# A change to a kernel

A Trainium2 kernel in Tile for eight cores. Each change is traced through the code before it is run; then its result is given, and at the end why.

## The inputs

From the reference program:

~~~python
D_MODEL = 1024
BATCH = 1
SEQ = 1024
DEPTH = 1
CHUNK = 64
Q_BLOCK = 128
SB_HEADS = 8
SB_HEAD_DIM = 64
SB_WIDTH = SB_HEADS * SB_HEAD_DIM
DA_HEADS = 4
DA_HEAD_DIM = 64
DA_V_DIM = 2 * DA_HEAD_DIM
DA_QK_WIDTH = DA_HEADS * 2 * DA_HEAD_DIM
DA_V_WIDTH = DA_HEADS * DA_V_DIM
D_FF = 2816
N_SUB = 3
EPS = 1e-6
NEG = -1e30
IN_SIZES = (SB_WIDTH, SB_WIDTH, SB_WIDTH, DA_QK_WIDTH, DA_QK_WIDTH, DA_V_WIDTH, D_MODEL, D_MODEL)
IN_WIDTH = sum(IN_SIZES)
IN_SPLITS = tuple(int(v) for v in np.cumsum(IN_SIZES)[:-1])
kernel_name = "hybrid_stickbreak_diffattn_macaron_block"
_drawn_inputs = setup_float32
def setup_float32(seed: int = 0) -> dict:
    key = jax.random.key(0)
    ks = jax.random.split(key, 24)
    f32 = jnp.float32
    def dense(k, shape, fan_in):
        return jax.random.normal(k, shape, f32) * fan_in ** -0.5
    L, D, F = DEPTH, D_MODEL, D_FF
    return {
        "x": jax.random.normal(ks[0], (BATCH, SEQ, D), f32),
        "c": jax.random.normal(ks[1], (BATCH, D), f32),
        "w_ada": dense(ks[2], (L, D, N_SUB * 3 * D), D),
        "b_ada": 0.01 * jax.random.normal(ks[3], (L, N_SUB * 3 * D), f32),
        "norm_pre": 1.0 + 0.05 * jax.random.normal(ks[4], (L, N_SUB, D), f32),
        "norm_post": 1.0 + 0.05 * jax.random.normal(ks[5], (L, N_SUB, D), f32),
        "ffn1_w_gate": dense(ks[6], (L, D, F), D),
        "ffn1_w_up": dense(ks[7], (L, D, F), D),
        "ffn1_w_down": dense(ks[8], (L, F, D), F),
        "w_in": dense(ks[9], (L, D, IN_WIDTH), D),
        "da_lambda_q1": 0.1 * jax.random.normal(ks[10], (L, DA_HEAD_DIM), f32),
        "da_lambda_k1": 0.1 * jax.random.normal(ks[11], (L, DA_HEAD_DIM), f32),
        "da_lambda_q2": 0.1 * jax.random.normal(ks[12], (L, DA_HEAD_DIM), f32),
        "da_lambda_k2": 0.1 * jax.random.normal(ks[13], (L, DA_HEAD_DIM), f32),
        "da_subln": 1.0 + 0.05 * jax.random.normal(ks[14], (L, DA_V_DIM), f32),
        "w_branch_sb": dense(ks[15], (L, SB_WIDTH, D), SB_WIDTH),
        "w_branch_da": dense(ks[16], (L, DA_V_WIDTH, D), DA_V_WIDTH),
        "w_out": dense(ks[17], (L, D, D), D),
        "ffn2_w_gate": dense(ks[18], (L, D, F), D),
        "ffn2_w_up": dense(ks[19], (L, D, F), D),
        "ffn2_w_down": dense(ks[20], (L, F, D), F),
    }
def setup_float32(seed=0):
    import zlib
    import numpy as np
    out = dict(_drawn_inputs(seed))
    spreads = {}
    factors = {'b_ada': 3.752,
     'da_lambda_q1': 198.08,
     'da_subln': 3.326,
     'da_lambda_q2': 40.2,
     'da_lambda_k2': 8.0}
    for name, (base, spread) in spreads.items():
        noise = np.random.default_rng([zlib.crc32(name.encode()), seed]).standard_normal(out[name].shape)
        drawn = base * np.exp(spread * noise) if base else spread * noise
        out[name] = __import__('jax').numpy.asarray(drawn.astype(out[name].dtype))
    for name, factor in factors.items():
        out[name] = (out[name] * factor).astype(out[name].dtype)
    return out
def setup_inputs():
    return {k: jnp.asarray(v).astype(jnp.bfloat16) for k, v in setup_float32(0).items()}
~~~

## The kernel

This version passes the check below. Parts that the changes do not touch are left out, as marked.

~~~python
from contextlib import ExitStack
from concourse import mybir
import concourse.bass as bass
from concourse.masks import make_identity
bf = mybir.dt.bfloat16
f32 = mybir.dt.float32
i32 = mybir.dt.int32
A = mybir.AluOpType
AF = mybir.ActivationFunctionType
AX = mybir.AxisListType
EIGHT = ("core_a", "core_b", "hbm")
EPS = 1e-6
CH = [(0, 512), (512, 512)]
MT = [(0, 128), (128, 128), (256, 96)]
NC = 2
TL = [64, 64]
PARTS = [[(0, 64)], [(0, 32), (32, 32)]]
MM = 0.27
def input_shard_spec():
    return {
        "c": (None, EIGHT),
        "w_ada": (None, EIGHT, None),
        "ffn1_w_gate": (None, None, EIGHT),
        "ffn1_w_up": (None, None, EIGHT),
        "ffn1_w_down": (None, EIGHT, None),
        "ffn2_w_gate": (None, None, EIGHT),
        "ffn2_w_up": (None, None, EIGHT),
        "ffn2_w_down": (None, EIGHT, None),
    }
class Weaver:
    def __init__(self):
        self.now = 0.0
        self.tasks = []
        self.events = {}
    def spawn(self, prio, gen, at=0.0):
        self.tasks.append([at, prio, len(self.tasks), gen, None])
    def fire(self, name, delay=0.0):
        self.events[name] = self.now + delay
    def run(self):
        while self.tasks:
            for t in self.tasks:
                if t[4] is not None and t[4] in self.events:
                    t[0] = max(t[0], self.events[t[4]])
                    t[4] = None
            free = [t for t in self.tasks if t[4] is None]
            assert free, [t[4] for t in self.tasks]
            first = min(t[0] for t in free)
            self.now = max(self.now, first)
            t = min((t for t in free if t[0] <= self.now), key=lambda t: (t[1], t[2]))
            try:
                y = next(t[3])
            except StopIteration:
                self.tasks.remove(t)
                continue
            if isinstance(y, str):
                t[4] = y
            else:
                self.now += y[0]
                t[0] = self.now + y[1]
def kernel(tc, ins, outs):
    nc = tc.nc
    fin = [[nc.dram_tensor(f"fin{c}_{h}", [8 * tn, 1024], bf) for h, (_, tn) in enumerate(PARTS[c])] for c in range(NC)]
    wv_ = Weaver()
    fire = wv_.fire
    E = mybir.EngineType
    es = ExitStack()
    with es:
        es.enter_context(tc.manual_schedule(engines={E.PE, E.Activation, E.DVE, E.Pool, E.SP}))
        keep = es.enter_context(tc.sbuf_pool(name="keep", bufs=1))
        tmp = es.enter_context(tc.sbuf_pool(name="tmp", bufs=1))
        ps_mm = es.enter_context(tc.psum_pool(name="ps_mm", bufs=2))
        ps_sc = es.enter_context(tc.psum_pool(name="ps_sc", bufs=2))
        ps_ex = es.enter_context(tc.psum_pool(name="ps_ex", bufs=1))
        ps_sm = es.enter_context(tc.psum_pool(name="ps_sm", bufs=1))
        def sm_tile(shape, dt=f32):
            return ps_sm.tile(list(shape), dt, name="smt", tag="sm")
        def mm_tile(shape=(128, 512), dt=f32):
            return ps_mm.tile(list(shape), dt, name="mmt", tag="mm")
        def ex_tile(shape=(128, 512), dt=f32):
            return ps_ex.tile(list(shape), dt, name="ext", tag="ex")
        def sc_tile(shape=(128, 1024), dt=f32):
            return ps_sc.tile(list(shape), dt, name="sct", tag="sc")
        W = [keep.tile([128, 8, CH[c][1]], bf, name=f"W{c}") for c in range(NC)]
        Z = [keep.tile([128, 8, CH[c][1]], bf, name=f"Z{c}") for c in range(NC)]
        Y = [keep.tile([128, 8, 2 * TL[c]], bf, name=f"Y{c}") for c in range(NC)]
        YS = [keep.tile([128, 8, 2 * TL[c]], bf, name=f"YS{c}") for c in range(NC)]
        U1s = [keep.tile([128, 8, TL[c]], bf, name=f"U1s{c}") for c in range(NC)]
        U2s = [keep.tile([128, 8, TL[c]], bf, name=f"U2s{c}") for c in range(NC)]
        hT = [keep.tile([128, 8, TL[c]], f32, name=f"hT{c}") for c in range(NC)]
        md0s = keep.tile([128, 16], f32, name="md0s")
        md0 = keep.tile([128, 8, 16], f32, name="md0")
        md1s = keep.tile([128, 56], f32, name="md1s")
        md1 = keep.tile([128, 8, 56], f32, name="md1")
# ... lines 94 to 100 left out
        sems = list(cc.sems)
        def send(dst, src, **kw):
            s = sems.pop()
            inc = cc.remote_dma_broadcast_einops(dst, src, remote_sem=s, **kw)
            cc.wait_inc(s, inc, acquire=[dst])
        last = {}
        def mm(*a, **k):
            last["pe"] = nc.tensor.matmul(*a, **k)
            return last["pe"]
        def load(out, in_, gate=None):
            d = nc.sync.dma_start(out=out, in_=in_)
            if gate is not None:
                tc.add_manual_dep(
                    d.ins,
                    gate.ins.name,
                    mybir.DependencyInfo(mybir.DependencyClass.Sync, mybir.DependencyReason.DATA),
                    reason="bulk load behind the exchanges",
                )
        p1 = tc.sbuf_pool(name="p1", bufs=1)
        p1p = p1.__enter__()
        wada0 = p1p.tile([128, 2048], bf, name="wada0")
        wada1 = p1p.tile([128, 7168], bf, name="wada1")
        rows = p1p.tile([128, 128], bf, name="rows")
        half = keep.tile([128, 1], f32, name="half")
# ... lines 125 to 131 left out
        xt = [p1p.tile([128, 2, 1024], bf, name=f"xt{i}") for i in range(4)]
        xs = [xt[i // 2][:, i % 2, :] for i in range(8)]
        def load_x(i):
            load(xt[i][:], ins["x"][0, 256 * i : 256 * i + 256, :].rearrange("(a p) f -> p a f", p=128))
        load_x(0)
        load_x(1)
        def ffn_tiles(n):
            wg = keep.tile([128, 8, 352], bf, name=f"wg{n}", tag="wg")
            wu = keep.tile([128, 8, 352], bf, name=f"wu{n}", tag="wu")
            wd = keep.tile([128, 3, 1024], bf, name=f"wd{n}", tag="wd")
            return wg, wu, wd
        def load_ffn(n, w, i, gate=None):
            if i < 2:
                v = ins[f"ffn{n}_w_{'gate' if i == 0 else 'up'}"][0].rearrange("(k p) f -> p k f", p=128)
                load(w[i][:], v, gate)
            else:
                d = ins[f"ffn{n}_w_down"][0]
                load(w[2][:, 0:2, :], d[0:256, :].rearrange("(k p) f -> p k f", p=128), gate)
                load(w[2][0:96, 2, :], d[256:352, :], gate)
# ... lines 151 to 155 left out
        warm = keep.tile([128, 1], f32, name="warm")
        nc.scalar.activation(warm[:], half[:], AF.Tanh)
        ident = keep.tile([128, 128], bf, name="ident")
        make_identity(nc, ident[:])
        def rsqrt(out, x, n):
            t = tmp.tile([128, n], f32, name="rs_t", tag=f"rs_t{n}", bufs=2)
            nc.vector.tensor_scalar(out.bitcast(i32), x.bitcast(i32), -0.5, 1597463007.0, A.mult, A.add)
            for _ in range(2):
                nc.vector.tensor_tensor(t[:], out, out, A.mult)
                nc.vector.scalar_tensor_tensor(t[:], t[:], -0.5, x, A.mult, A.mult)
                nc.vector.scalar_tensor_tensor(out, t[:], 1.5, out, A.add, A.mult)
        prow = mm_tile((128, 128), bf)
        nc.tensor.transpose(prow[:], rows[:], ident[:])
        cols = keep.tile([128, 128], f32, name="cols")
        nc.vector.tensor_copy(cols[:], prow[:])
        cs = keep.tile([128, 1], f32, name="cs")
        csb = keep.tile([128, 1], bf, name="csb")
        nc.scalar.activation(cs[:], cols[:, 120:121], AF.Tanh, scale=0.5)
        nc.vector.scalar_tensor_tensor(cs[:], cs[:], 1.0, cols[:, 120:121], A.add, A.mult)
        nc.vector.tensor_scalar(csb[:], cs[:], 0.5, None, A.mult)
        pm = ex_tile((128, 16))
        for j in range(16):
# ... lines 178 to 184 left out
        def warm_pe(n):
            p = sm_tile((128, 512))
            for _ in range(n):
                nc.tensor.matmul(p[:], ident[:], wada0[:, 0:512], start=True, stop=True)
        xsq = [p1p.tile([128, 1024], bf, name=f"xsq{j}") for j in range(2)]
        rsx = []
        pt_turn = [0]
        def pt_tile():
            pt_turn[0] += 1
            if pt_turn[0] % 2:
                return mm_tile((128, 512), bf)
            return sc_tile((128, 512), bf)
        def x_squares(h):
            ms = keep.tile([128, 4], f32, name=f"ms{h}")
            rs = keep.tile([128, 4], f32, name=f"rs{h}")
            for i in range(4):
                x_ = xs[4 * h + i]
                if h or i % 2 == 0:
                    nc.scalar.activation(xsq[0][:], x_, AF.Square, scale=1.0 / 32, accum_out=ms[:, i : i + 1])
                else:
                    nc.vector.tensor_tensor_reduce(xsq[1][:], x_, x_, 1.0 / 1024, 0.0, A.mult, A.add, ms[:, i : i + 1])
            nc.vector.tensor_scalar(ms[:], ms[:], EPS, None, A.add)
            rsqrt(rs[:], ms[:], 4)
            for i in range(4):
                x_ = xs[4 * h + i]
                if h:
                    nc.gpsimd.tensor_scalar(x_, x_, rs[:, i : i + 1], None, A.mult)
                elif i == 2:
                    nc.scalar.activation(x_, x_, AF.Copy, scale=rs[:, i : i + 1])
                else:
                    nc.vector.tensor_scalar(x_, x_, rs[:, i : i + 1], None, A.mult)
        def x_transposes(h, fp):
            for f in (2 * fp, 2 * fp + 1):
                pt = pt_tile()
                for i in range(4):
                    nc.tensor.transpose(
                        pt[:, 128 * i : 128 * i + 128], xs[4 * h + i][:, 128 * f : 128 * f + 128], ident[:]
                    )
                if f % 2:
                    nc.scalar.activation(
                        W[h][:, f, :], pt[:], AF.Identity, scale=a0[:, f : f + 1], bias=s0[:, f : f + 1]
                    )
                else:
                    nc.vector.tensor_scalar(W[h][:, f, :], pt[:], a0[:, f : f + 1], s0[:, f : f + 1], A.mult, A.add)
        warm_pe(10)
        x_squares(0)
        red0 = keep.tile([128, 16], f32, name="red0")
        nc.vector.tensor_reduce(red0[:], md0[:].rearrange("p r v -> p v r"), AX.X, A.add)
        a0 = keep.tile([128, 8], f32, name="a0")
        s0 = keep.tile([128, 8], f32, name="s0")
        nc.vector.tensor_tensor(s0[:], red0[:, 0:8], cols[:, 0:8], A.add)
        nc.vector.tensor_tensor(a0[:], red0[:, 8:16], cols[:, 8:16], A.add)
        nc.vector.scalar_tensor_tensor(a0[:], a0[:], 1.0, cols[:, 72:80], A.add, A.mult)
        for fp in range(4):
            x_transposes(0, fp)
        onesD = keep.tile([128, 128], bf, name="onesD")
        onesV = keep.tile([128, 128], bf, name="onesV")
        negm = keep.tile([128, 128], bf, name="negm")
        tab = keep.tile([128, 8, 4], f32, name="tab")
        sel = keep.tile([128, 4], f32, name="sel")
        B = keep.tile([128, 1024], f32, name="B")
        lqk = keep.tile([128, 4, 64], bf, name="lqk")
        subln = keep.tile([128, 1], bf, name="subln")
        coef = keep.tile([128, 1], f32, name="coef")
        sub = keep.tile([128, 1], f32, name="sub")
        def prep1():
            x_squares(1)
            yield 0.0, 11.0
            for fp in range(4):
                x_transposes(1, fp)
                yield 0.6, 0.5
            fire("W1")
        xo = p1p.tile([128, 1024], bf, name="xo")
        wq = keep.tile([128, 8, 128], bf, name="wq")
        wk = keep.tile([128, 8, 128], bf, name="wk")
        wv = keep.tile([128, 8, 192], bf, name="wv")
        wga = keep.tile([128, 8, 1024], bf, name="wga", tag="wga")
        wgd = keep.tile([128, 8, 1024], bf, name="wgd")
        win = ins["w_in"][0].rearrange("(k p) n -> p k n", p=128)
        D = {}
        def loads():
            yield 0.0, 1.0
            for c in range(NC):
                load(
                    xo[c * TL[c] : (c + 1) * TL[c], :],
                    ins["x"][0, bass.ds(pid * TL[c] + CH[c][0], TL[c]), :],
                    last["pe"],
                )
            fire("xo", 4.0)
            for h in range(4):
                load(wada1[:, 1792 * h : 1792 * h + 1792], ins["w_ada"][0, :, 2048 + 1792 * h : 3840 + 1792 * h], last["pe"])
                yield 0.0, 1.6
            fire("wada1", 2.5)
            for dst, off in (
                (wk[:, :, 0:64], o64 + 512),
                (wk[:, :, 64:128], o64 + 2048),
                (wq[:, :, 0:64], o64),
                (wq[:, :, 64:128], o64 + 1536),
                (wv[:, :, 0:64], o64 + 1024),
            ):
                load(dst, win[:, :, bass.ds(off, 64)], last["pe"])
                yield 0.0, 1.8
            load(wv[:, :, 64:192], win[:, :, bass.ds(o128 + 2560, 128)], last["pe"])
            yield 0.0, 1.8
            for t, off in ((wga, 3072), (wgd, 4096)):
                for k in range(0, 8, 2):
                    load(t[:, k : k + 2, :], win[:, k : k + 2, off : off + 1024], last["pe"])
                    yield 0.0, 1.9
            yield "p2"
            for n, w in (("w_branch_sb", D["wsb"]), ("w_branch_da", D["wda"])):
                for k in range(0, 4, 2):
                    load(w[:, k : k + 2], ins[n][0].rearrange("(k p) f -> p k f", p=128)[:, k : k + 2], last["pe"])
                    yield 0.0, 1.9
            yield "ffn11"
            D["w2"] = ffn_tiles(2)
            for i in range(3):
                load_ffn(2, D["w2"], i, last["pe"])
                yield 0.0, 2.5
            fire("w2", 2.0)
            yield "gA1"
            D["wo"] = keep.tile([128, 8, 1024], bf, name="wo", tag="wga")
            for k in range(0, 8, 2):
                load(
                    D["wo"][:, k : k + 2],
                    ins["w_out"][0].rearrange("(k p) f -> p k f", p=128)[:, k : k + 2],
                    last["pe"],
                )
            fire("wo", 4.0)
        def consts():
            nc.vector.memset(onesD[:], 1.0 / 1024)
            nc.vector.memset(onesV[:], 1.0 / 128)
            for j, n in enumerate(("da_lambda_q1", "da_lambda_k1", "da_lambda_q2", "da_lambda_k2")):
                nc.gpsimd.dma_start(out=lqk[:, j, :], in_=ins[n][0:1, :].to_broadcast([128, 64]))
            nc.gpsimd.dma_start(out=subln[:], in_=ins["da_subln"][0].rearrange("(p o) -> p o", o=1))
            yield 0.0, 0.0
            nc.gpsimd.memset(negm[:], 0.0)
            nc.gpsimd.affine_select(
                out=negm[:], in_=negm[:], compare_op=A.is_gt, fill=-1e30, base=0, pattern=[[1, 128]], channel_multiplier=-1
            )
            for r in range(8):
                nc.gpsimd.memset(tab[:, r, 0:1], -8.0 * 2.0 ** (-2.0 * (r // 2 + 1)))
                nc.gpsimd.memset(tab[:, r, 1:2], float(r % 2))
                nc.gpsimd.memset(tab[:, r, 2:3], float(1 - r % 2))
            nc.gpsimd.memset(tab[:, :, 3:4], 0.0)
            nc.gpsimd.iota(B[:].bitcast(i32), pattern=[[1, 1024]], base=-896, channel_multiplier=-1)
            yield 0.0, 6.0
            vpid = nc.vector.partition_id()
            nc.vector.tensor_copy(sel[:], tab[:, bass.ds(vpid, 1), :].rearrange("p o f -> p (o f)"))
            nc.scalar.activation(B[:], B[:].bitcast(i32), AF.Abs)
            yield 0.0, 1.5
            nc.vector.tensor_scalar(B[:], B[:], sel[:, 0:1], None, A.mult)
            nc.vector.memset(B[0:64, 960:1024], -8e30)
            lt = keep.tile([128, 64], f32, name="lt")
            ls = keep.tile([128, 2], f32, name="ls")
            for j in range(2):
                nc.vector.tensor_tensor_reduce(
                    lt[:], lqk[:, 2 * j, :], lqk[:, 2 * j + 1, :], 1.0, 0.0, A.mult, A.add, ls[:, j : j + 1]
                )
            yield 0.0, 1.0
            le = keep.tile([128, 2], f32, name="le")
            nc.scalar.activation(le[:], ls[:], AF.Exp)
            lam = keep.tile([128, 1], f32, name="lam")
            nc.vector.tensor_tensor(lam[:], le[:, 0:1], le[:, 1:2], A.subtract)
            nc.vector.tensor_scalar(lam[:], lam[:], 0.2, sel[:, 1:2], A.add, A.mult)
            nc.vector.tensor_tensor(coef[:], sel[:, 2:3], lam[:], A.subtract)
            nc.vector.tensor_scalar(sub[:], subln[:], 0.8, None, A.mult)
            fire("consts", 0.5)
        def own():
            yield "xo"
            px = ex_tile((128, 8, 128), bf)
            for f in range(8):
                nc.tensor.transpose(px[:, f, :], xo[:, 128 * f : 128 * f + 128], ident[:])
            for c in range(NC):
                nc.vector.tensor_copy(hT[c][:], px[:, :, c * TL[c] : (c + 1) * TL[c]])
            yield 0.7, 0.0
        G, av, sv = [], [a0], [s0[:]]
        def modul():
            yield "xo"
            yield "wada1"
            pm1 = ex_tile((128, 56))
            for j in range(56):
                mm(pm1[:, j : j + 1], wada1[:, 128 * j : 128 * j + 128], csb[:], start=True, stop=True)
            nc.vector.tensor_copy(md1s[:], pm1[:])
            send(md1[:], md1s[:], repeat="R p v -> S p R v")
            yield 3.0, 4.0
            mdb = keep.tile([128, 56], f32, name="mdb")
            nc.vector.tensor_reduce(mdb[:], md1[:].rearrange("p r v -> p v r"), AX.X, A.add)
            nc.vector.tensor_tensor(mdb[:], mdb[:], cols[:, 16:72], A.add)
            def vec(v):
                return mdb[:, 8 * (v - 2) : 8 * (v - 2) + 8]
            for i in range(3):
                g = keep.tile([128, 8], f32, name=f"G{i}")
                nc.vector.scalar_tensor_tensor(
                    g[:], vec(3 * i + 2), 0.5, cols[:, 96 + 8 * i : 104 + 8 * i], A.mult, A.mult
                )
                G.append(g)
            for i in (1, 2):
                a = keep.tile([128, 8], f32, name=f"a{i}")
                nc.vector.scalar_tensor_tensor(
                    a[:], vec(3 * i + 1), 1.0, cols[:, 72 + 8 * i : 80 + 8 * i], A.add, A.mult
                )
                av.append(a)
                sv.append(vec(3 * i))
            fire("mod", 2.0)
        def swap():
            yield "W1"
            yield "mod"
            p1.__exit__(None, None, None)
            p2 = es.enter_context(tc.sbuf_pool(name="p2", bufs=1, reuse_waits="tile"))
            D["p2"] = p2
            D["wsb"] = p2.tile([128, 4, 1024], bf, name="wsb")
            D["wda"] = p2.tile([128, 4, 1024], bf, name="wda")
            D["QT"] = p2.tile([128, 1024], bf, name="QT")
            D["KT"] = p2.tile([128, 1024], bf, name="KT")
            D["V"] = p2.tile([128, 8, 256], bf, name="V")
            fire("p2")
        def bc8(v, n):
            return v.rearrange("p (f o) -> p f o", o=1).to_broadcast([128, 8, n])
        def bct(v, n, m=8):
            return v.rearrange("p (o t) -> p o t", o=1).to_broadcast([128, m, n])
        def ffn(n, c, rhs, need, parts, dst):
            for e in need:
                yield e
            wg, wu, wd = w1 if n == 1 else D["w2"]
            T = CH[c][1]
            hs = []
            for m0, m in MT:
                pg = mm_tile()
                for k in range(8):
                    mm(pg[0:m, 0:T], wg[:, k, m0 : m0 + m], rhs(k), start=k == 0, stop=k == 7)
                th = tmp.tile([128, T], f32, name="th", bufs=2)
                nc.scalar.activation(th[0:m], pg[0:m, 0:T], AF.Tanh, scale=0.5)
                nc.vector.scalar_tensor_tensor(th[0:m], th[0:m], 1.0, pg[0:m, 0:T], A.add, A.mult)
                yield 8 * MM, 0.0
                pu = mm_tile()
                for k in range(8):
                    mm(pu[0:m, 0:T], wu[:, k, m0 : m0 + m], rhs(k), start=k == 0, stop=k == 7)
                hh = tmp.tile([128, T], bf, name="hh", bufs=3)
                nc.vector.scalar_tensor_tensor(hh[0:m], th[0:m], 0.5, pu[0:m, 0:T], A.mult, A.mult)
                hs.append(hh)
                yield 8 * MM, 0.0
            tn = parts[0][1]
            nb = 512 // (8 * tn)
            S = keep.tile([128, len(parts), 8, 8, tn], bf, name="S", tag="S")
            for h, (lo, _) in enumerate(parts):
                for f0 in range(0, 8, nb):
                    odd = (f0 // nb) % 2
                    pd = (mm_tile if odd else sc_tile)((128, nb, 8, tn))
                    for b in range(nb):
                        f = f0 + b
                        for k, (m0, m) in enumerate(MT):
                            mm(
                                pd[:, b],
                                wd[0:m, k, 128 * f : 128 * f + 128],
                                hs[k][0:m].rearrange("p (s t) -> p s t", s=8)[:, :, lo : lo + tn],
                                start=k == 0,
                                stop=k == 2,
                            )
                    o = S[:, h, :, f0 : f0 + nb, :]
                    src = pd[:].rearrange("p b s t -> p s b t")
                    if odd:
                        nc.scalar.copy(o, src)
                    else:
                        nc.vector.tensor_copy(o, src)
                    yield 3 * MM, 0.0
                d = dst[:] if len(parts) == 1 else dst[:, :, 8 * lo : 8 * lo + 8 * tn]
                send(d, S[:, h].rearrange("p s f t -> p s (f t)"), rearrange="R p S n -> S p R n")
                fire(f"F{n}{c}{h}", 0.6 + 0.06 * tn + 0.8)
            fire(f"ffn{n}{c}")
        def psum_sum(R, n):
            p = ex_tile()
            for r in range(8):
                mm(p[:, 0:n], ident[:], R[:, r], start=r == 0, stop=r == 7)
            return p
        def meansq_mm(sq, tl):
            pss = ex_tile((128, tl))
            for f in range(8):
                mm(pss[:], onesD[:], sq[:, f, :], start=f == 0, stop=f == 7)
            ms = tmp.tile([128, tl], f32, name="msq", tag=f"msq{tl}", bufs=2)
            nc.vector.tensor_scalar(ms[:], pss[:], EPS, None, A.add)
            rs = tmp.tile([128, tl], f32, name="rsq", tag=f"rsq{tl}", bufs=2)
            rsqrt(rs[:], ms[:], tl)
            return rs
        def square(src, scale, tl):
            sq = tmp.tile([128, 8, tl], bf, name="sq", tag="sq", bufs=3)
            nc.scalar.activation(sq[:].rearrange("p f t -> p (f t)"), src, AF.Square, scale=scale)
            return sq
        def post(p, i, h, scale, tl, out, cost):
            n = 8 * tl
            yg = tmp.tile([128, 8, tl], f32, name="yg", tag="yg", bufs=2)
            sq = square(p[:, 0:n], scale, tl)
            nc.vector.tensor_tensor(
                yg[:], p[:, 0:n].rearrange("p (f t) -> p f t", f=8), bc8(G[i][:], tl), A.mult
            )
            yield cost, 1.0
            rs = meansq_mm(sq, tl)
            nc.vector.tensor_tensor(yg[:], yg[:], bct(rs[:], tl), A.mult)
            nc.vector.tensor_tensor(out, h, yg[:], A.add)
        def pre(i, c, dst):
            tl = TL[c]
            sq = square(hT[c][:].rearrange("p f t -> p (f t)"), 1.0, tl)
            ua = tmp.tile([128, 8, tl], f32, name="ua", tag="ua", bufs=2)
            nc.gpsimd.tensor_tensor(ua[:], hT[c][:], bc8(av[i][:], tl), A.mult)
            yield 0.4, 4.8
            rs = meansq_mm(sq, tl)
            nc.vector.tensor_tensor(ua[:], ua[:], bct(rs[:], tl), A.mult)
            nc.vector.tensor_tensor(dst[:], ua[:], bc8(sv[i], tl), A.add)
            yield 0.4, 0.0
        def rhs0(c):
            return lambda k: W[c][:, k, :]
        def rhsg(t, c):
            v = t[:].rearrange("p r (f t) -> p r f t", f=8)
            return lambda k: v[:, :, k, :]
        def exchange1(c):
            yield f"F1{c}0"
            yield "mod"
            p = psum_sum(Z[c], 8 * TL[c])
            yield from post(p, 0, hT[c][:], 1.0, TL[c], hT[c][:], 8 * MM)
            yield from pre(1, c, U1s[c])
            send(W[c][:], U1s[c][:].rearrange("p f t -> p (f t)"), repeat="R p n -> S p R n")
            fire(f"U1s{c}", 3.5)
            fire(f"U1{c}", 3.5 + 3.6)
        TG = [[keep.tile([128, 8 * TL[c]], f32, name=f"tg{c}{b}") for b in range(2)] for c in range(NC)]
        def gates(c):
            yield f"U1s{c}"
            for br, w in enumerate((wga, wgd)):
                pg = mm_tile()
                tl = TL[c]
                for f in range(8):
                    for k in range(8):
                        mm(
                            pg[:, f * tl : (f + 1) * tl],
                            w[:, k, 128 * f : 128 * f + 128],
                            U1s[c][:, k, :],
                            start=k == 0,
                            stop=k == 7,
                        )
                nc.scalar.activation(TG[c][br][:], pg[:, 0 : 8 * tl], AF.Tanh, scale=0.5)
                if br == 0:
                    fire(f"gA{c}", 0.0)
                yield 2.4, 0.0
            fire(f"g{c}")
        def attention(c):
            t0, T = CH[c]
            nr = 128 // TL[c]
            nq = T // 128
            yield f"U1{c}"
            yield "p2"
            yield "consts"
# ... lines 534 to 538 left out
            def u_copy(i):
                uc = p2.tile([128, 8, nr, TL[c]], bf, name="uc", tag="row", bufs=4)
                nc.vector.tensor_copy(uc[:], Wv[:, :, nr * i : nr * i + nr, :])
                return uc
            ucs = [u_copy(0)]
            for w, dst, eng in ((wk, KT, 0), (wq, QT, 1)):
# ... lines 545 to 547 left out
                if eng:
                    nc.scalar.copy(dst[:, t0 : t0 + T], p[:, 0:T])
                else:
                    nc.vector.tensor_copy(dst[:, t0 : t0 + T], p[:, 0:T])
                yield 8 * MM, 0.0
            def v_proj(i):
                uc = ucs.pop()
                if i + 1 < nq:
                    ucs.append(u_copy(i + 1))
                p = mm_tile((128, 192))
                for k in range(8):
                    mm(p[:], uc[:, k].rearrange("p r t -> p (r t)"), wv[:, k, :], start=k == 0, stop=k == 7)
                kt = t0 // 128 + i
                nc.vector.tensor_scalar(V[:, kt, 0:64], p[:, 0:64], sel[:, 2:3], None, A.mult)
                nc.vector.tensor_scalar(V[:, kt, 64:128], p[:, 0:64], sel[:, 1:2], None, A.mult)
                nc.scalar.copy(V[:, kt, 128:256], p[:, 64:192])
            def scores(i):
                qt = t0 // 128 + i
                N = 128 * (qt + 1)
                qs = slice(128 * qt, 128 * qt + 128)
                pz = sc_tile()
                for n0 in range(0, N, 512):
                    n1 = min(N, n0 + 512)
                    end = n1 == N
                    mm(pz[:, n0:n1], QT[0:64, qs], KT[0:64, n0:n1], start=True, stop=not end, skip_group_check=True)
                    if end:
                        mm(pz[:, N - 128 : N], negm[:], ident[:], start=False, stop=True, skip_group_check=True)
                t = p2.tile([128, 1025], f32, name="t", bufs=2)
# ... lines 576 to 581 left out
                mx = tmp.tile([128, 1], f32, name="mx", bufs=3)
# ... lines 583 to 586 left out
                pe = p2.tile([128, 1024], bf, name="pe", tag="row", bufs=4)
                sm = tmp.tile([128, 1], f32, name="sm", bufs=3)
# ... lines 589 to 592 left out
                w = p2.tile([128, 1024], bf, name="w", tag="row", bufs=4)
# ... lines 594 to 597 left out
            def turn(i, src, a):
                nb = t0 // 128 + i + 1
                ptp = mm_tile((128, 8, 128), bf)
                for b in range(nb):
                    nc.tensor.transpose(ptp[:, b, :], src[:, 128 * b : 128 * b + 128], ident[:])
                wT = p2.tile([128, 8, 128], bf, name=f"wT{a}", bufs=1)
                nc.scalar.copy(wT[:, 0:nb, :], ptp[:, 0:nb, :])
                return wT
            def values(i, wTs):
                nb = t0 // 128 + i + 1
                po = sm_tile((128, 2, nr, TL[c]))
                for a, wT in wTs:
                    for b in range(nb):
                        mm(po[:, a], V[:, b, 128 * a : 128 * a + 128], wT[:, b, :], start=b == 0, stop=b == nb - 1)
                nc.vector.tensor_copy(
                    YS[c][:, nr * i : nr * i + nr, :].rearrange("p s (a t) -> p s a t", a=2),
                    po[:].rearrange("p a s t -> p s a t"),
                )
            def size(i):
                return (t0 // 128 + i + 1) / 8.0
# ... lines 618 to 640 left out
        def mix(c):
# ... lines 642 to 647 left out
            ya = tmp.tile([128, 4, tl], bf, name="ya")
            yd = tmp.tile([128, 4, tl], f32, name="yd")
            nc.vector.tensor_tensor(yd[:], Yv[:, :, 0, tl:], Yv[:, :, 1, tl:], A.add)
            sq = tmp.tile([128, 4, tl], bf, name="sqd")
# ... lines 652 to 656 left out
            ms = tmp.tile([128, 4 * tl], f32, name="msd")
            nc.vector.tensor_scalar(ms[:], pss[:, 0 : 4 * tl], EPS, None, A.add)
            rs = tmp.tile([128, 4 * tl], f32, name="rsd")
            rsqrt(rs[:], ms[:], 4 * tl)
            ydn = tmp.tile([128, 4, tl], bf, name="ydn")
            nc.vector.scalar_tensor_tensor(
                ydn[:], yd[:], sub[:], rs[:].rearrange("p (a t) -> p a t", a=4), A.mult, A.mult
            )
            yield f"g{c}"
            mg = tmp.tile([128, n], f32, name="mg")
            mgb = tmp.tile([128, 8, tl], bf, name="mgb")
            for br, (w, y) in enumerate(((D["wsb"], ya), (D["wda"], ydn))):
# ... lines 669 to 678 left out
                        )
                if br == 0:
                    nc.vector.scalar_tensor_tensor(mg[:], tg[:], 1.0, pb[:, 0:n], A.add, A.mult)
                    yield 1.2, 1.0
                else:
                    nc.vector.scalar_tensor_tensor(tg[:], tg[:], 1.0, pb[:, 0:n], A.add, A.mult)
                    nc.vector.tensor_tensor(mgb[:].rearrange("p f t -> p (f t)"), mg[:], tg[:], A.add)
                    yield 1.2, 1.5
            yield "wo"
            pz = ex_tile()
            for f in range(8):
                for k in range(8):
                    mm(
                        pz[:, f * tl : (f + 1) * tl],
                        D["wo"][:, k, 128 * f : 128 * f + 128],
                        mgb[:, k, :],
                        start=k == 0,
                        stop=k == 7,
                    )
            fire(f"mix{c}")
            yield from post(pz, 1, hT[c][:], 0.5, tl, hT[c][:], 2.4)
            yield from pre(2, c, U2s[c])
            send(Z[c][:], U2s[c][:].rearrange("p f t -> p (f t)"), repeat="R p n -> S p R n")
            fire(f"U2{c}", 3.5 + 3.6)
        def final(c, h):
            lo, tn = PARTS[c][h]
            n = 8 * tn
            yield f"F2{c}{h}"
            src = W[c][:] if len(PARTS[c]) == 1 else W[c][:, :, 8 * lo : 8 * lo + n]
            p = psum_sum(src, n)
            hb = tmp.tile([128, 8, tn], bf, name="hb", tag="hb")
            yield from post(p, 2, hT[c][:, :, lo : lo + tn], 1.0, tn, hb[:], 8 * MM * tn / 64)
            yield 0.4, 4.0
            pt = ex_tile((tn, 1024), bf)
            for f in range(8):
                nc.tensor.transpose(pt[:, 128 * f : 128 * f + 128], hb[:, f, :], ident[:])
            FS = tmp.tile([tn, 1024], bf, name="FS", tag="FS")
            nc.vector.tensor_copy(FS[:], pt[:])
            send(fin[c][h][:, :], FS[:], repeat="R t f -> S (R t) f")
            t0, T = CH[c]
            o = outs[0][0, t0 : t0 + T, :].rearrange("(r t) f -> r t f", r=8)[:, lo : lo + tn, :]
            nc.sync.dma_start(out=o, in_=fin[c][h][:, :].rearrange("(r t) f -> r t f", r=8))
            yield 0.6, 0.0
        sp = wv_.spawn
        sp(0, loads())
        sp(1, prep1(), 4.0)
        sp(2, consts(), 1.0)
        sp(2, own())
        sp(1, modul())
        sp(0, swap())
        sp(5, ffn(1, 0, rhs0(0), [], PARTS[0], Z[0]))
        sp(5, ffn(1, 1, rhs0(1), ["W1", "ffn10"], PARTS[0], Z[1]))
        for c in range(NC):
            sp(1, exchange1(c))
            sp(3, gates(c))
            sp(2, attention(c))
            sp(2, mix(c))
        sp(6, ffn(2, 0, rhsg(Z[0], 0), ["ffn11", "w2", "U20"], PARTS[0], W[0]))
        sp(6, ffn(2, 1, rhsg(Z[1], 1), ["ffn20", "w2", "U21"], PARTS[1], W[1]))
        for c in range(NC):
            for h in range(len(PARTS[c])):
                sp(1, final(c, h))
        wv_.run()
~~~

## The check

Each version is built for the chip and then run in the instruction-level simulator with its race detector on. The run must end, and the outputs must be finite and agree with the reference within bounds. A version can fail by a data race, a semaphore race, a deadlock, NaN or inf, wrong values, a read of memory that it has not written, or a refusal by the build. The simulator fills memory that was never written with NaN and refuses most reads of bytes that still belong to an earlier tile. Tile gives a tile its slot at its first write; tiles of one tag take their slots in the order in which the code first writes them, while other ready work may be reordered; a deadlock over slots is found when the kernel is built.

## Change 1, to the kernel above

~~~diff
--- before.py
+++ after.py
@@ -10,11 +10,12 @@
 AX = mybir.AxisListType
 EIGHT = ("core_a", "core_b", "hbm")
 EPS = 1e-6
-CH = [(0, 512), (512, 512)]
+CH = [(0, 512), (512, 256), (768, 256)]
 MT = [(0, 128), (128, 128), (256, 96)]
-NC = 2
-TL = [64, 64]
-PARTS = [[(0, 64)], [(0, 32), (32, 32)]]
+NC = len(CH)
+TL = [t // 8 for _, t in CH]
+TO = [t // 8 for t, _ in CH]
+PARTS = [[(0, t)] for t in TL]
 MM = 0.27
 def input_shard_spec():
     return {
@@ -158,7 +159,7 @@
         ident = keep.tile([128, 128], bf, name="ident")
         make_identity(nc, ident[:])
         def rsqrt(out, x, n):
-            t = tmp.tile([128, n], f32, name="rs_t", tag=f"rs_t{n}", bufs=2)
+            t = tmp.tile([128, n], f32, name="rs_t", tag="rs_s" if n <= 64 else "rs_l", bufs=2 if n <= 64 else 1)
             nc.vector.tensor_scalar(out.bitcast(i32), x.bitcast(i32), -0.5, 1597463007.0, A.mult, A.add)
             for _ in range(2):
                 nc.vector.tensor_tensor(t[:], out, out, A.mult)
@@ -195,39 +196,42 @@
                 return mm_tile((128, 512), bf)
             return sc_tile((128, 512), bf)
         def x_squares(h):
+            tiles = [CH[h][0] // 128 + i for i in range(CH[h][1] // 128)]
             ms = keep.tile([128, 4], f32, name=f"ms{h}")
             rs = keep.tile([128, 4], f32, name=f"rs{h}")
-            for i in range(4):
-                x_ = xs[4 * h + i]
+            n = len(tiles)
+            for i in range(n):
+                x_ = xs[tiles[i]]
                 if h or i % 2 == 0:
                     nc.scalar.activation(xsq[0][:], x_, AF.Square, scale=1.0 / 32, accum_out=ms[:, i : i + 1])
                 else:
                     nc.vector.tensor_tensor_reduce(xsq[1][:], x_, x_, 1.0 / 1024, 0.0, A.mult, A.add, ms[:, i : i + 1])
-            nc.vector.tensor_scalar(ms[:], ms[:], EPS, None, A.add)
-            rsqrt(rs[:], ms[:], 4)
-            for i in range(4):
-                x_ = xs[4 * h + i]
-                if h:
-                    nc.gpsimd.tensor_scalar(x_, x_, rs[:, i : i + 1], None, A.mult)
-                elif i == 2:
+            if h:
+                yield 0.0, 2.5
+            nc.vector.tensor_scalar(ms[:, 0:n], ms[:, 0:n], EPS, None, A.add)
+            rsqrt(rs[:, 0:n], ms[:, 0:n], n)
+            for i in range(n):
+                x_ = xs[tiles[i]]
+                if i == 2:
                     nc.scalar.activation(x_, x_, AF.Copy, scale=rs[:, i : i + 1])
                 else:
                     nc.vector.tensor_scalar(x_, x_, rs[:, i : i + 1], None, A.mult)
-        def x_transposes(h, fp):
-            for f in (2 * fp, 2 * fp + 1):
-                pt = pt_tile()
-                for i in range(4):
-                    nc.tensor.transpose(
-                        pt[:, 128 * i : 128 * i + 128], xs[4 * h + i][:, 128 * f : 128 * f + 128], ident[:]
-                    )
-                if f % 2:
-                    nc.scalar.activation(
-                        W[h][:, f, :], pt[:], AF.Identity, scale=a0[:, f : f + 1], bias=s0[:, f : f + 1]
-                    )
-                else:
-                    nc.vector.tensor_scalar(W[h][:, f, :], pt[:], a0[:, f : f + 1], s0[:, f : f + 1], A.mult, A.add)
+        def x_transposes(h, f):
+            t0, T = CH[h]
+            pt = pt_tile()
+            for i in range(T // 128):
+                nc.tensor.transpose(
+                    pt[:, 128 * i : 128 * i + 128], xs[t0 // 128 + i][:, 128 * f : 128 * f + 128], ident[:]
+                )
+            if f % 2:
+                nc.scalar.activation(
+                    W[h][:, f, :], pt[:, 0:T], AF.Identity, scale=a0[:, f : f + 1], bias=s0[:, f : f + 1]
+                )
+            else:
+                nc.vector.tensor_scalar(W[h][:, f, :], pt[:, 0:T], a0[:, f : f + 1], s0[:, f : f + 1], A.mult, A.add)
         warm_pe(10)
-        x_squares(0)
+        for _ in x_squares(0):
+            pass
         red0 = keep.tile([128, 16], f32, name="red0")
         nc.vector.tensor_reduce(red0[:], md0[:].rearrange("p r v -> p v r"), AX.X, A.add)
         a0 = keep.tile([128, 8], f32, name="a0")
@@ -235,8 +239,8 @@
         nc.vector.tensor_tensor(s0[:], red0[:, 0:8], cols[:, 0:8], A.add)
         nc.vector.tensor_tensor(a0[:], red0[:, 8:16], cols[:, 8:16], A.add)
         nc.vector.scalar_tensor_tensor(a0[:], a0[:], 1.0, cols[:, 72:80], A.add, A.mult)
-        for fp in range(4):
-            x_transposes(0, fp)
+        for f in range(8):
+            x_transposes(0, f)
         onesD = keep.tile([128, 128], bf, name="onesD")
         onesV = keep.tile([128, 128], bf, name="onesV")
         negm = keep.tile([128, 128], bf, name="negm")
@@ -247,13 +251,15 @@
         subln = keep.tile([128, 1], bf, name="subln")
         coef = keep.tile([128, 1], f32, name="coef")
         sub = keep.tile([128, 1], f32, name="sub")
-        def prep1():
-            x_squares(1)
-            yield 0.0, 11.0
-            for fp in range(4):
-                x_transposes(1, fp)
-                yield 0.6, 0.5
-            fire("W1")
+        def prep():
+            for c in range(1, NC):
+                yield from x_squares(c)
+                yield 0.0, 2.5
+                for f in range(8):
+                    x_transposes(c, f)
+                    if f % 2:
+                        yield 0.3, 1.2
+                fire(f"W{c}")
         xo = p1p.tile([128, 1024], bf, name="xo")
         wq = keep.tile([128, 8, 128], bf, name="wq")
         wk = keep.tile([128, 8, 128], bf, name="wk")
@@ -266,7 +272,7 @@
             yield 0.0, 1.0
             for c in range(NC):
                 load(
-                    xo[c * TL[c] : (c + 1) * TL[c], :],
+                    xo[TO[c] : TO[c] + TL[c], :],
                     ins["x"][0, bass.ds(pid * TL[c] + CH[c][0], TL[c]), :],
                     last["pe"],
                 )
@@ -295,7 +301,7 @@
                 for k in range(0, 4, 2):
                     load(w[:, k : k + 2], ins[n][0].rearrange("(k p) f -> p k f", p=128)[:, k : k + 2], last["pe"])
                     yield 0.0, 1.9
-            yield "ffn11"
+            yield f"ffn1{NC - 1}"
             D["w2"] = ffn_tiles(2)
             for i in range(3):
                 load_ffn(2, D["w2"], i, last["pe"])
@@ -355,7 +361,7 @@
             for f in range(8):
                 nc.tensor.transpose(px[:, f, :], xo[:, 128 * f : 128 * f + 128], ident[:])
             for c in range(NC):
-                nc.vector.tensor_copy(hT[c][:], px[:, :, c * TL[c] : (c + 1) * TL[c]])
+                nc.vector.tensor_copy(hT[c][:], px[:, :, TO[c] : TO[c] + TL[c]])
             yield 0.7, 0.0
         G, av, sv = [], [a0], [s0[:]]
         def modul():
@@ -387,7 +393,7 @@
                 sv.append(vec(3 * i))
             fire("mod", 2.0)
         def swap():
-            yield "W1"
+            yield f"W{NC - 1}"
             yield "mod"
             p1.__exit__(None, None, None)
             p2 = es.enter_context(tc.sbuf_pool(name="p2", bufs=1, reuse_waits="tile"))
@@ -402,27 +408,33 @@
             return v.rearrange("p (f o) -> p f o", o=1).to_broadcast([128, 8, n])
         def bct(v, n, m=8):
             return v.rearrange("p (o t) -> p o t", o=1).to_broadcast([128, m, n])
-        def ffn(n, c, rhs, need, parts, dst):
+        def ffn(n, c, rhs, need, dst):
             for e in need:
                 yield e
             wg, wu, wd = w1 if n == 1 else D["w2"]
             T = CH[c][1]
+            parts = PARTS[c] if n == 2 else [(0, TL[c])]
+            cost = T / 512 * MM
             hs = []
             for m0, m in MT:
                 pg = mm_tile()
                 for k in range(8):
                     mm(pg[0:m, 0:T], wg[:, k, m0 : m0 + m], rhs(k), start=k == 0, stop=k == 7)
+                    if k == 3 and T > 256:
+                        yield 4 * cost, 0.0
                 th = tmp.tile([128, T], f32, name="th", bufs=2)
                 nc.scalar.activation(th[0:m], pg[0:m, 0:T], AF.Tanh, scale=0.5)
                 nc.vector.scalar_tensor_tensor(th[0:m], th[0:m], 1.0, pg[0:m, 0:T], A.add, A.mult)
-                yield 8 * MM, 0.0
+                yield (4 if T > 256 else 8) * cost, 0.0
                 pu = mm_tile()
                 for k in range(8):
                     mm(pu[0:m, 0:T], wu[:, k, m0 : m0 + m], rhs(k), start=k == 0, stop=k == 7)
+                    if k == 3 and T > 256:
+                        yield 4 * cost, 0.0
                 hh = tmp.tile([128, T], bf, name="hh", bufs=3)
                 nc.vector.scalar_tensor_tensor(hh[0:m], th[0:m], 0.5, pu[0:m, 0:T], A.mult, A.mult)
                 hs.append(hh)
-                yield 8 * MM, 0.0
+                yield (4 if T > 256 else 8) * cost, 0.0
             tn = parts[0][1]
             nb = 512 // (8 * tn)
             S = keep.tile([128, len(parts), 8, 8, tn], bf, name="S", tag="S")
@@ -446,7 +458,7 @@
                         nc.scalar.copy(o, src)
                     else:
                         nc.vector.tensor_copy(o, src)
-                    yield 3 * MM, 0.0
+                    yield 3 * MM * nb * tn / 64, 0.0
                 d = dst[:] if len(parts) == 1 else dst[:, :, 8 * lo : 8 * lo + 8 * tn]
                 send(d, S[:, h].rearrange("p s f t -> p s (f t)"), rearrange="R p S n -> S p R n")
                 fire(f"F{n}{c}{h}", 0.6 + 0.06 * tn + 0.8)
@@ -460,9 +472,9 @@
             pss = ex_tile((128, tl))
             for f in range(8):
                 mm(pss[:], onesD[:], sq[:, f, :], start=f == 0, stop=f == 7)
-            ms = tmp.tile([128, tl], f32, name="msq", tag=f"msq{tl}", bufs=2)
+            ms = tmp.tile([128, tl], f32, name="msq", tag="msq", bufs=2)
             nc.vector.tensor_scalar(ms[:], pss[:], EPS, None, A.add)
-            rs = tmp.tile([128, tl], f32, name="rsq", tag=f"rsq{tl}", bufs=2)
+            rs = tmp.tile([128, tl], f32, name="rsq", tag="rsq", bufs=2)
             rsqrt(rs[:], ms[:], tl)
             return rs
         def square(src, scale, tl):
@@ -499,11 +511,11 @@
             yield f"F1{c}0"
             yield "mod"
             p = psum_sum(Z[c], 8 * TL[c])
-            yield from post(p, 0, hT[c][:], 1.0, TL[c], hT[c][:], 8 * MM)
+            yield from post(p, 0, hT[c][:], 1.0, TL[c], hT[c][:], 8 * MM * TL[c] / 64)
             yield from pre(1, c, U1s[c])
             send(W[c][:], U1s[c][:].rearrange("p f t -> p (f t)"), repeat="R p n -> S p R n")
-            fire(f"U1s{c}", 3.5)
-            fire(f"U1{c}", 3.5 + 3.6)
+            fire(f"U1s{c}", 2.5)
+            fire(f"U1{c}", 3.5 + 0.7 + 2.9 * TL[c] / 64)
         TG = [[keep.tile([128, 8 * TL[c]], f32, name=f"tg{c}{b}") for b in range(2)] for c in range(NC)]
         def gates(c):
             yield f"U1s{c}"
@@ -522,7 +534,7 @@
                 nc.scalar.activation(TG[c][br][:], pg[:, 0 : 8 * tl], AF.Tanh, scale=0.5)
                 if br == 0:
                     fire(f"gA{c}", 0.0)
-                yield 2.4, 0.0
+                yield 2.4 * tl / 64, 0.0
             fire(f"g{c}")
         def attention(c):
             t0, T = CH[c]
@@ -549,7 +561,7 @@
                     nc.scalar.copy(dst[:, t0 : t0 + T], p[:, 0:T])
                 else:
                     nc.vector.tensor_copy(dst[:, t0 : t0 + T], p[:, 0:T])
-                yield 8 * MM, 0.0
+                yield 8 * MM * T / 512, 0.0
             def v_proj(i):
                 uc = ucs.pop()
                 if i + 1 < nq:
@@ -679,11 +691,11 @@
                         )
                 if br == 0:
                     nc.vector.scalar_tensor_tensor(mg[:], tg[:], 1.0, pb[:, 0:n], A.add, A.mult)
-                    yield 1.2, 1.0
+                    yield 1.2 * tl / 64, 1.0
                 else:
                     nc.vector.scalar_tensor_tensor(tg[:], tg[:], 1.0, pb[:, 0:n], A.add, A.mult)
                     nc.vector.tensor_tensor(mgb[:].rearrange("p f t -> p (f t)"), mg[:], tg[:], A.add)
-                    yield 1.2, 1.5
+                    yield 1.2 * tl / 64, 1.5
             yield "wo"
             pz = ex_tile()
             for f in range(8):
@@ -696,14 +708,17 @@
                         stop=k == 7,
                     )
             fire(f"mix{c}")
-            yield from post(pz, 1, hT[c][:], 0.5, tl, hT[c][:], 2.4)
+            yield from post(pz, 1, hT[c][:], 0.5, tl, hT[c][:], 2.4 * tl / 64)
             yield from pre(2, c, U2s[c])
             send(Z[c][:], U2s[c][:].rearrange("p f t -> p (f t)"), repeat="R p n -> S p R n")
-            fire(f"U2{c}", 3.5 + 3.6)
+            fire(f"U2{c}", 3.5 + 0.7 + 2.9 * TL[c] / 64)
+        fins = [(c, h) for c in range(NC) for h in range(len(PARTS[c]))]
         def final(c, h):
             lo, tn = PARTS[c][h]
             n = 8 * tn
             yield f"F2{c}{h}"
+            if c or h:
+                yield f"fin{fins.index((c, h)) - 1}"
             src = W[c][:] if len(PARTS[c]) == 1 else W[c][:, :, 8 * lo : 8 * lo + n]
             p = psum_sum(src, n)
             hb = tmp.tile([128, 8, tn], bf, name="hb", tag="hb")
@@ -718,24 +733,26 @@
             t0, T = CH[c]
             o = outs[0][0, t0 : t0 + T, :].rearrange("(r t) f -> r t f", r=8)[:, lo : lo + tn, :]
             nc.sync.dma_start(out=o, in_=fin[c][h][:, :].rearrange("(r t) f -> r t f", r=8))
+            fire(f"fin{fins.index((c, h))}")
             yield 0.6, 0.0
         sp = wv_.spawn
         sp(0, loads())
-        sp(1, prep1(), 4.0)
+        sp(1, prep(), 4.0)
         sp(2, consts(), 1.0)
         sp(2, own())
         sp(1, modul())
         sp(0, swap())
-        sp(5, ffn(1, 0, rhs0(0), [], PARTS[0], Z[0]))
-        sp(5, ffn(1, 1, rhs0(1), ["W1", "ffn10"], PARTS[0], Z[1]))
+        sp(5, ffn(1, 0, rhs0(0), [], Z[0]))
+        for c in range(1, NC):
+            sp(5, ffn(1, c, rhs0(c), [f"W{c}", f"ffn1{c - 1}"], Z[c]))
         for c in range(NC):
             sp(1, exchange1(c))
+            sp(2, attention(c))
             sp(3, gates(c))
-            sp(2, attention(c))
-            sp(2, mix(c))
-        sp(6, ffn(2, 0, rhsg(Z[0], 0), ["ffn11", "w2", "U20"], PARTS[0], W[0]))
-        sp(6, ffn(2, 1, rhsg(Z[1], 1), ["ffn20", "w2", "U21"], PARTS[1], W[1]))
+            sp(3, mix(c))
+        for c in range(NC):
+            sp(6, ffn(2, c, rhsg(Z[c], c), [f"ffn2{c - 1}" if c else f"ffn1{NC - 1}", "w2", f"U2{c}"], W[c]))
         for c in range(NC):
             for h in range(len(PARTS[c])):
-                sp(1, final(c, h))
+                sp(7, final(c, h))
         wv_.run()
~~~

### Trace

1. Hunks in order.
 - `CH` becomes three chunks, so `TL=[64,32,32]`, `TO=[0,64,96]`, `PARTS=[[(0,64)],[(0,32)],[(0,32)]]`.
 - `rsqrt`: tags `rs_s` (two slots) and `rs_l` (one).
 - `x_squares` becomes a generator over `tiles`; the Pool scaling moves to DVE.
 - `x_transposes(h, f)` does one feature block; `prep` fires `W1`, `W2`.
 - `loads` and `own` use `TO`; one wait becomes `ffn1{NC - 1}`.
 - `swap` waits for `W{NC - 1}`.
 - `ffn` picks its own parts and yields after k=3 when T is 512.
 - `msq`, `rsq` tags merge over sizes.
 - Costs and event delays change in `exchange1`, `gates`, `attention`, `mix`.
 - `final` is chained by `fin` events; spawn order and priorities change.

2. Indices. Chunk 1 starts at 512, so `tiles=[4,5]`; chunk 2 gives `[6,7]`. `xs` has eight entries. `pt` is 512 wide and `pt[:, 0:T]` reads 256 columns, which two transposes wrote. `W[1]` is [128,8,256], so `W[h][:, f, :]` matches. `ms[:, 0:n]` reads only the two columns that `accum_out` wrote. The call `for _ in x_squares(0): pass` drains the generator, so chunk 0 is emitted. Shapes agree.

3. `xo`: rows 0:64, 64:96 and 96:128 come from `pid*TL[c] + CH[c][0]`. All 128 rows are written before the eight transposes, and `px[:, :, TO[c]:TO[c]+TL[c]]` reads back the same rows. `hT` therefore holds each core's own tokens.

4. Does the paused accumulation in `ffn` lose its bank? With T=512, `pg` has k=0..3 issued, then `yield 4 * cost, 0.0`, and another task may take an `mm` tile. Tag `mm` has two slots. The other printed users (`x_transposes`, `gates`, `v_proj`, `turn`, the projections) emit all writes and the reader within one step. The next tile can take the slot those just freed while `pg` keeps its own, as slots come from a free pool. Only one `ffn` is active at a time through the `ffn1*`/`ffn2*` events, so no second half-filled tile exists. The Trainium skill's PSUM page says a `first_mm` clears bits only in its own bank and quadrants, and the intervening groups sit in the other bank; k=4..7 still add.

5. Down projection with tn=32: nb = 512//256 = 2, `pd` is (128,2,8,32) fp32, 2048 bytes, one bank. The b=0 group closes before b=1 begins, so a clear by b=1's start does no harm. Turns f0=0,2,4,6 alternate sc, mm, sc, mm. `S` is 8·8·32·2 = 4096 bytes under a tag sized for 8192. `send(d, S...)` sends 8×256 into `Z[1]` of [128,8,256].

6. Buffer reuse across cores: `W[c]` is overwritten by U1 after `F1{c}0`, and U1 depends on every core's partial, so every core has finished reading `W[c]`. `Z[c]` is overwritten by U2 only after attention over that chunk, which needs every core's U1. The third chunk has its own buffers. No new overlap appears.

7. Attention: nr = 128//32 = 4 and nq = 2, so `nr * i` covers 0:4 and 4:8. For chunk 1, qt=4 gives N=640: pieces 0:512 and 512:640, with the mask at 512:640. For chunk 2, qt=7 gives N=1024. Key columns of earlier chunks must be emitted first; `attention(1)` has the lower index at equal priority and starts from the earlier `U11`. Part of this task and of `mix` is left out.

8. Semaphores: `sems.pop()` per send. Printed sends rise with the extra chunk: one more F1, U1 and U2, while F2 and fin stay at three each. The size of `cc.sems` is in left-out lines, so nothing is concluded.

9. Shared weight slots. `ffn_tiles(2)` reuses `wg`, `wu`, `wd`, and its wait moved to `ffn12`, after the last reader of `w1`. The companion wait did not move: `yield "gA1"`, followed by `D["wo"] = keep.tile([128, 8, 1024], bf, name="wo", tag="wga")`. Pool `keep` has bufs=1. `gates(c)` now runs for c=0,1,2, each reading `wga` at br=0, and `gA2` is fired but nobody waits for it. So `wo` may be requested while a reader of its predecessor remains.

10. Is `wo` really requested first? After `ffn12`, `loads` spends 3×2.5 = 7.5 and then finds `gA1`. Gates of chunk 2 need `U1s2`: 0.6+0.06·32+0.8 = 3.3 for F120, about 1.1+1.0 in `post`, 0.4+4.8+0.4 in `pre`, then 2.5; near 13.5 after `ffn12`. If `gA1` has fired by about 7.5, the `wo` loads are emitted before the `gates(2)` matmuls.

11. What follows? The slot cannot be given while `wga` has an unfinished accessor, so the data is not overwritten; a race closes there. The SP load waits for the `gates(2)` matmuls on PE. The event `wo` fires 4.0 after emission regardless, letting `mix(0)` emit matmuls on `D["wo"]`. TensorE matmuls stay in program order by the Trainium skill's TensorE page. If those precede `gates(2)`, PE waits for `wo`, `wo` waits for `wga`, and `wga` waits for a matmul behind on PE: a cycle.

12. Which comes first? `mix` and `gates` both have priority 3, and `mix(0)` was spawned before `gates(2)`, so a tie goes to `mix(0)`. Chunk 0's attention has priority 2 against 5 for `ffn`, so it proceeds while `ffn(1,1)` and `ffn(1,2)` fill gaps and `ffn12` is postponed, and with it `U1s2` by another 13.5. `wo` opens at about 11.5 after `ffn12`, ahead of `U1s2`. If `mix(0)` is already parked at `yield "wo"`, it wins. The left-out attention steps set the exact time, so the order is likely rather than certain.

13. `final`: `fins` has three entries; final 1 waits `fin0`, final 2 waits `fin1`, each fired before its last yield. The chain follows the `ffn2` order, so it ends.

14. Weighing: shapes, banks and cross-core reuse close. The stale `gA1` before a tile sharing the single `wga` slot leaves a reader behind the new tile, and a PE/SP cycle over that slot is the most likely first failure. If `gates(2)` is emitted ahead of `mix(0)`'s output projection, the slot wait alone keeps it correct. The forecast is a deadlock found at the build, with a sizeable chance of passing.

Verdict before the run: it deadlocks (chance of passing: 42 in 100).

### Result

The version passed the check.

## Why change 1 passed

A near version deadlocked:

~~~text
concourse.bass_interp.DeadlockException: Deadlock detected!
Tile ext_3117 (needed by I-3118, InstMatmult from kernel.py::726) is waiting for a slot of tag 'ex' of pool 'ps_ex' (bufs=1); all of that tag's slots are held by ext_3095.
Tile hb_3032 (needed by I-3094, InstTensorTensor from kernel.py::494) is waiting for a slot of tag 'hb' (without tag= or offset=, a tile's tag is its name) of pool 'tmp' (bufs=1); all of that tag's slots are held by hb_3018.
If the tiles on a line above must be live at the same time, raise bufs= for their tag or give some of them another tag.
[cut]
~~~

From that version to this one:

~~~diff
--- before.py
+++ after.py
@@ -713,8 +713,11 @@
             send(Z[c][:], U2s[c][:].rearrange("p f t -> p (f t)"), repeat="R p n -> S p R n")
             fire(f"U2{c}", 3.5 + 0.7 + 2.9 * TL[c] / 64)
+        fins = [(c, h) for c in range(NC) for h in range(len(PARTS[c]))]
         def final(c, h):
             lo, tn = PARTS[c][h]
             n = 8 * tn
             yield f"F2{c}{h}"
+            if c or h:
+                yield f"fin{fins.index((c, h)) - 1}"
             src = W[c][:] if len(PARTS[c]) == 1 else W[c][:, :, 8 * lo : 8 * lo + n]
             p = psum_sum(src, n)
@@ -731,4 +734,5 @@
             o = outs[0][0, t0 : t0 + T, :].rearrange("(r t) f -> r t f", r=8)[:, lo : lo + tn, :]
             nc.sync.dma_start(out=o, in_=fin[c][h][:, :].rearrange("(r t) f -> r t f", r=8))
+            fire(f"fin{fins.index((c, h))}")
             yield 0.6, 0.0
         sp = wv_.spawn
~~~

The delicate place is `final`. It writes `hb`, a tag of `tmp` with one slot, at the end of `post`, then stops at `yield 0.4, 4.0`. Only afterwards do its transposes into `pt = ex_tile(...)` read `hb`. The three finals share that slot and the single `ex` slot.

The added `yield f"fin{fins.index((c, h)) - 1}"` keeps a later final from starting until the earlier one has emitted its transposes, its `FS` copy, its send and its store. No second `hb` can then be written inside the pause.

In the near version those lines are absent. I-3094 is at line 494, which by the hunk headers is the `out` add in `post`; it needs `hb_3032`, while `hb_3018` holds the slot. I-3118 is at line 726, the transpose in `final`; it needs `ext_3117`, while `ext_3095` holds the slot. The transposes that would release `hb_3018` are I-3118 itself or stand behind it on PE. `ext_3095` is numbered after I-3094, and every `ex` tile whose reader is printed is read on DVE, so its DVE reader is queued behind I-3094, which closes the cycle. The message does not name its owner, but the 22 numbers from 3095 to 3116 are what one `meansq_mm` and the two DVE operations after it in `post` use, which fits the `pss` of the third final.

The deciding rule comes from the message and the code: a single slot is not handed on until its holder's accesses finish, and the reported cycle closes only because DVE, one of the engines listed in `manual_schedule`, keeps the emitted order. The `ex` tiles whose creation and readers are both printed, `pt` included, have those readers emitted before the next yield, so none of them is held open across a yield as `hb` is.

On a chip. No chip run of this version is shown, and a pass in the simulator leaves that open.

The trace in hindsight. Step 12 went wrong. It says "If `mix(0)` is already parked at `yield "wo"`, it wins" and lets that become the likely case, though no printed time shows when `mix(0)` reaches that yield. Its own condition was never established, so the printed lines supported a risk, not a first failure. Step 14 carries the error on when it calls this cycle "the most likely first failure" and forecasts a deadlock.

The passing version does still have the early `yield "gA1"` before `wo` takes the `wga` slot. The cycle needs `mix(0)`'s output matmuls emitted before the `gates(2)` matmuls. The pass implies that order did not arise in this schedule; other timings are not run.

Step 13 examined only whether the `fin` chain ends. It did not ask what the chain protects. The printed `hb` tile with tag `hb`, and the `yield 0.4, 4.0` between its write and its transposes, showed that overlapping finals could block each other and that the added wait prevents it.

To carry over. When tasks are woven by yields under a manual schedule, find each single-slot tile whose write and last reader lie on opposite sides of a yield, and check that an event keeps a second task of the same kind out of that gap. A cycle that needs a particular emission order should be forecast only if the printed events and delays produce that order.
